# A change to a kernel

A Trainium2 kernel in raw Bass. Each change is traced through the code before it is run; then its result is given, and at the end why.

## The inputs

From the reference program:

~~~python
D_MODEL = 1024
BATCH = 1
SEQ = 128
DEPTH = 2
DEC_BATCH = 1
DEC_SEQ = 512
PAST_LEN = 128
GRID_W = 64
N_MIXERS = 2
N_DA = (DEPTH + 1) // 2
N_MLA = DEPTH // 2
DA_HEADS = 8
DA_HEAD_DIM = 64
DA_V_DIM = 2 * DA_HEAD_DIM
MLA_HEADS = 16
MLA_Q_LORA = 512
MLA_KV_LORA = 256
MLA_NOPE = 64
MLA_ROPE = 32
MLA_QK_DIM = MLA_NOPE + MLA_ROPE
MLA_V_DIM = 64
PEER_HEADS = 8
PEER_N_KEYS = 128
PEER_N_EXPERTS = PEER_N_KEYS * PEER_N_KEYS
PEER_KEY_DIM = 256
PEER_HALF = PEER_KEY_DIM // 2
PEER_TOPK = 16
Q_BLOCK = 128
TOK_BLOCK = 128
ROPE_BASE = 10000.0
EPS = 1e-6
kernel_name = "hybrid_diffattn_mla_peer_prefix_dit_step"
~~~

The reference program's inputs, by name, type and shape:

~~~text
x_prompt: float32 [1, 128, 1024]
x_sample: float32 [1, 512, 1024]
cache_da_k: float32 [1, 1, 128, 16, 64]
cache_da_v: float32 [1, 1, 128, 8, 128]
cache_mla_ckv: float32 [1, 1, 128, 256]
cache_mla_kpe: float32 [1, 1, 128, 32]
c: float32 [1, 1024]
c_ctx: float32 [1024]
norm1: float32 [2, 1024]
norm2: float32 [2, 1024]
ada_w: float32 [2, 1024, 6144]
ada_b: float32 [2, 6144]
da_wq: float32 [1, 1024, 1024]
da_wk: float32 [1, 1024, 1024]
da_wv: float32 [1, 1024, 1024]
da_wo: float32 [1, 1024, 1024]
da_q_norm: float32 [1, 64]
da_k_norm: float32 [1, 64]
da_lq1: float32 [1, 64]
da_lk1: float32 [1, 64]
da_lq2: float32 [1, 64]
da_lk2: float32 [1, 64]
da_subln: float32 [1, 128]
mla_wdq: float32 [1, 1024, 512]
mla_qa_norm: float32 [1, 512]
mla_wuq: float32 [1, 512, 1536]
mla_wdkv: float32 [1, 1024, 288]
mla_kv_norm: float32 [1, 256]
mla_wukv: float32 [1, 256, 2048]
mla_q_norm: float32 [1, 96]
mla_k_norm: float32 [1, 96]
mla_wo: float32 [1, 1024, 1024]
peer_wq: float32 [2, 1024, 2048]
peer_keys: float32 [2, 8, 2, 128, 128]
peer_u: float32 [2, 16384, 1024]
peer_v: float32 [2, 16384, 1024]
~~~

## The kernel

This version passes the check below. Parts that the changes do not touch are left out, as marked.

~~~python
from contextlib import ExitStack
import numpy as np
import concourse.bass as bass
from concourse import mybir
F32 = mybir.dt.float32
F32R = mybir.dt.float32r
U32 = mybir.dt.uint32
F16 = mybir.dt.float16
ALU = mybir.AluOpType
ACT = mybir.ActivationFunctionType
AX = mybir.AxisListType.X
P = 128
D = 1024
DC = D // P
TS, TP, TC = 512, 128, 128
T = TS + TP
TK = T + TC
SEG = ((0, 0, TS), (1, TS, T))
EPS = 1e-6
HDA, DDA, VDA = 8, 64, 128
HM, DN, DR, DV = 16, 64, 32, 64
# ... lines 22 to 29 left out
TB = T // P
BT = 24
TD = 3 * P
GB = (3, 4)
GSLOTS = 6
# ... lines 35 to 40 stand in the diff
N_CHUNKS = 28
def mixed(nc, cst, inp, outs, g_dram, x_dram):
    es = ExitStack()
    sems = {}
    def sem(name):
        if name not in sems:
            sems[name] = es.enter_context(nc.semaphore(name))
        return sems[name]
    def sb(stack, name, shape, dt=F32):
        return stack.enter_context(nc.sbuf_tensor(name, shape, dt))
    xT = sb(es, "xT", [P, DC, T])
    hT = sb(es, "hT", [P, DC, T])
    mod = sb(es, "mod", [P, 2, 48, 2])
    ada_b = sb(es, "ada_b", [P, 2, 48])
    c_in = sb(es, "c_in", [P, DC, 2])
    c_silu = sb(es, "c_silu", [P, DC, 2])
# ... lines 57 to 65 left out
    ring = sb(es, "ring", [P, SLOTS, 4096])
    ps = es.enter_context(nc.psum_tensor("ps", [P, 8, 512], F32))
    ones, ident, rot_da, rot_pe = (consts[:, k, :] for k in range(4))
# ... lines 69 to 74 left out
    def chunk_in(e, j):
        e.wait_ge(sem(f"chunk_in{j % SLOTS}"), 16 * (j // SLOTS + 1))
    def load_chunk(sp, ring, j, read):
        if j - SLOTS in read:
            sp.wait_ge(*read[j - SLOTS])
        sp.dma_start(ring[:, j % SLOTS, :], inp["wts"][j]).then_inc(sem(f"chunk_in{j % SLOTS}"), 16)
    def mod_rows(pe, out, w):
        for dc in range(DC):
            mm = pe.matmul(out, c_silu[:, dc, :], w[:, dc, :], start=dc == 0, stop=dc == DC - 1)
        return mm
    def mod_turn(pe, out, rows):
        for nb in range(rows.shape[-1] // P):
            mm = pe.transpose(out[:, 2 * nb:2 * nb + 2], rows[:, nb * P:(nb + 1) * P], ident[0:2, 0:2])
        return mm
    def add_bias(v, l, k0, k1, src):
        return v.tensor_tensor(mod[:, l, k0:k1, :], src.rearrange("p (k c) -> p k c", c=2),
                               ada_b[:, l, k0:k1].unsqueeze(2).to_broadcast([P, k1 - k0, 2]), ALU.add)
    def scale_norm(v, l, half):
        m = mod[:, l, 24 * half + 8:24 * half + 16, :]
        return v.scalar_tensor_tensor(m, m, 1.0, norms[:, 2 * half + l, :].unsqueeze(2).to_broadcast([P, DC, 2]),
                                      ALU.add, ALU.mult)
    def modulation(ring, lam_in, indT, mrow):
        with nc.Block() as block:
            @block.sync
            def _(sp):
                sp.dma_start(c_in[:], inp["c_in"]).then_inc(sem("c_in"), 16)
                for j in range(SLOTS):
                    sp.dma_start(ring[:, j, :], inp["wts"][j]).then_inc(sem(f"chunk_in{j}"), 16)
                for name, t in (("norms", norms), ("gains", gains), ("lam_in", lam_in),
                                ("consts", consts), ("ada_b", ada_b), ("ind", ind), ("iota", iota),
                                ("xT", xT)):
                    sp.dma_start(t[:], inp[name]).then_inc(sem("inputs_in"), 16)
                sp.dma_start(indT[:], inp["indT"]).then_inc(sem("inputs_in"), 16)
                for j in range(SLOTS, J_WQ + 3):
                    load_chunk(sp, ring, j, {j - SLOTS: (sem("ada_mm"), j - SLOTS + 1)})
            @block.tensor
            def _(pe):
                def turn(j):
                    pe.wait_ge(sem("ada_row"), j + 1)
                    mod_turn(pe, ps[:, 6, 8 * j:8 * j + 8], mrow[:, j % 2, :]).then_inc(sem("ada_t"), 1)
                pe.wait_ge(sem("silu"), 1)
                pe.wait_ge(sem("inputs_in"), 16 * 9)
                for j in range(N_FIRST):
# ... lines 118 to 121 left out
                    mod_rows(pe, ps[0:2, 4 + j % 2, :], w).then_inc(sem("ada_mm"), 1)
# ... lines 123 to 126 left out
            def _(act):
                act.wait_ge(sem("c_in"), 16)
                act.activation(c_silu[:], c_in[:], ACT.Silu).then_inc(sem("silu"), 1)
                act.wait_ge(sem("mod_v"), 4)
                act.activation(lam[:, 0:2], lam[:, 0:2], ACT.Exp).then_inc(sem("silu"), 1)
                for j in range(N_FIRST):
                    act.wait_ge(sem("ada_mm"), j + 1)
                    if j >= 2:
                        act.wait_ge(sem("ada_t"), j - 1)
                    act.copy(mrow[:, j % 2, :], ps[0:2, 4 + j % 2, :]).then_inc(sem("ada_row"), 1)
# ... lines 137 to 139 left out
                s = sem("mod_v")
# ... lines 141 to 161 left out
            def _(act):
                for k in on_act:
                    act.activation(sq[:, k, :], xT[:, k, :], ACT.Square).then_inc(sem(n + "sq"), 1)
                act.wait_ge(sem(n + "mm"), 1)
                act.activation(small[:, 0:TB], ps[:, 0:TB, 0], ACT.Sqrt, bias=eps[:], scale=1.0 / D).then_inc(sem(n + "sd"), 1)
                for k in range(DC):
                    for c, a, b in SEG:
                        act.wait_ge(sem(n + "v"), 4 + 2 * k + c)
                        act.activation(hT[:, k, a:b], hT[:, k, a:b], ACT.Identity,
                                       bias=mod[:, l, 24 * half + k, c:c + 1])
            @block.tensor
            def _(pe):
                for j in range(4):
                    pe.wait_ge(sem(n + "pair"), j + 1)
                    for tb in range(TB):
                        mm = pe.matmul(ps[:, tb, 0:1], sq[:, 2 * j, tb * P:(tb + 1) * P], ones[:, 0:1],
                                       start=j == 0, stop=j == 3)
                mm.then_inc(sem(n + "mm"), 1)
                pe.wait_ge(sem(n + "v"), 3)
                for tb in range(TB):
                    mm = pe.matmul(bank2(6)[:, tb * P:(tb + 1) * P], small[:, 8 + tb:9 + tb].to_broadcast([P, P]), ident,
                                   start=True, stop=True)
                mm.then_inc(sem(n + "bc"), 1)
# ... lines 185 to 201 left out
    def diff_qkv(ring, indT, qT, kT, V, rsq, cos, sin, scr, abuf):
        acc = [scr[:, k, 0:512].rearrange("p (c n) -> p c n", c=2) for k in (0, 3)]
        sd_q, sd_k, turned = scr[0:16, 4, :], scr[0:16, 0, :], scr[:, 5, :]
        V_BANKS = (0, 2, 6, 7)
        with nc.Block() as block:
# ... lines 207 to 223 left out
            def _(pe):
                def column_sums(m):
                    pe.wait_ge(sem("ad_acc"), 2 * DC * (m + 1))
                    for nb in range(2):
                        for c in range(2):
                            at = 256 + 4 * (m // 2) + 2 * nb + c
                            mm = pe.matmul(ps[:, 1 + 2 * (m % 2), at:at + 1], acc[m % 2][:, c, nb * P:(nb + 1) * P],
                                           ones[:, 0:1], start=True, stop=True)
                    mm.then_inc(sem("ad_sum"), 1)
# ... lines 233 to 309 left out
                act.wait_ge(sem("ad_sum"), N_MID)
# ... lines 311 to 316 left out
            def _(pool):
                for m in range(N_MID):
                    if m >= 2:
                        pool.wait_ge(sem("ad_acc"), 2 * DC * (m - 1))
                    pool.dma_start(abuf[:, m % 2, :], inp["ada_mid"][m]).then_inc(sem(f"ada_in{m % 2}"), 16)
            @block.vector
            def _(v):
                def weigh(m):
                    s = sem("ad_acc")
# ... lines 326 to 328 left out
                        v.wait_ge(sem("ad_sum"), m - 1)
                    for dc in range(DC):
                        for c in range(2):
                            a, by = acc[m % 2][:, c, :], c_silu[:, dc, c:c + 1]
# ... lines 333 to 362 left out
                v.wait_ge(sem("ad_sum"), N_MID)
                odd = lambda a: a.rearrange("p (a b k) c -> p b a k c", b=2, k=2)
# ... lines 365 to 368 left out
                                    ALU.add).then_inc(sem("mod_v"), 1)
                v.wait_ge(sem("mod_v"), 11)
                scale_norm(v, 0, 1).then_inc(sem("mod_v"), 1)
# ... lines 372 to 375 left out
    def diff_attention(qT, kT, V, rsq, oT, pr, pT, zall):
# ... lines 377 to 379 left out
        with nc.Block() as block:
            @block.sync
            def _(sp):
                sp.wait_ge(sem("stored"), 32)
            @block.tensor
            def _(pe):
                def scores(w):
                    hd, qb = items[w]
                    for c in range(2):
                        q = qT[64 * c:64 * c + 64, hd, qb * P:(qb + 1) * P]
                        k = kT[64 * c:64 * c + 64, hd, :]
                        if w:
                            pe.wait_ge(sem("da_exp"), 2 * (w - 1) + c + 1)
                        if qb < 4:
                            pe.matmul(ps[:, 2 * c, :], q, k[:, 0:TS], start=True, stop=True)
                            mm = pe.matmul(ps[:, 2 * c + 1, 0:TC], q, k[:, T:TK], start=True, stop=True)
                        else:
                            mm = pe.matmul(ps[:, 2 * c, 0:TP], q, k[:, TS:T], start=True, stop=True)
                        mm.then_inc(sem("da_s"), 1)
# ... lines 399 to 425 left out
            def _(v):
# ... lines 427 to 430 left out
                def at(w, k):
# ... lines 432 to 489 left out
    def diff_out(ring, oT, zall, j0, nxt, sq, rinv, hi, lo, wh, wl):
# ... lines 491 to 493 left out
        with nc.Block() as block:
            @block.sync
            def _(sp):
                read = {j0 + c: (sem(n + "wl"), 4 * (c + 1)) for c in range(2)}
                for j in nxt:
                    load_chunk(sp, ring, j, read)
            @block.tensor
            def _(pe):
                def spread(h):
                    if h >= 2:
                        pe.wait_ge(sem("sub_v"), h - 1)
                    for tb in range(TB):
                        at = tb * HDA + h
# ... lines 507 to 509 left out
                for h in range(HDA):
                    pe.wait_ge(sem("sub_sq"), h + 1)
                    for tb in range(TB):
                        at = tb * HDA + h
# ... lines 514 to 532 left out
                    mm.then_inc(sem(n + "mm"), 1)
# ... lines 534 to 540 left out
                        act.wait_ge(sem(n + "mm"), nb - 1)
# ... lines 542 to 557 left out
            def _(v):
# ... lines 559 to 577 left out
                v.scalar_tensor_tensor(rinv[:], z, VDA * EPS, sums, ALU.mult, ALU.add).then_inc(sem("sub_r"), 1)
# ... lines 579 to 585 left out
                for nb in range(DC):
                    v.wait_ge(sem(n + "mm"), nb + 1)
                    for c, a, b in parts:
                        src = ps[:, 2 * (nb % 4) + a // 320, a % 320:a % 320 + b - a]
                        v.scalar_tensor_tensor(xT[:, nb, a:b], src, mod[:, 0, 16 + nb, c:c + 1],
                                               xT[:, nb, a:b], ALU.mult, ALU.add).then_inc(sem(n + "v"), 1)
                    if nb + 2 < DC:
                        rest_w(nb + 2)
    def out_product(l, ring, oT, j0, nxt, hi, lo, wh, wl):
        n = "wo_"
        parts = ((0, 0, 320), (0, 320, TS), (1, TS, T))
        with nc.Block() as block:
            @block.sync
            def _(sp):
                read = {j0 + c: (sem(n + "wl"), 4 * (c + 1)) for c in range(2)}
                for j in nxt:
                    load_chunk(sp, ring, j, read)
            @block.tensor
            def _(pe):
                for nb in range(DC):
                    pe.wait_ge(sem(n + "wl"), nb + 1)
                    if nb >= 4:
                        pe.wait_ge(sem(n + "v"), 3 * (nb - 3))
                    for c in range(DC):
                        if nb == 0:
                            pe.wait_ge(sem(n + "ol"), c + 1)
                        for w, o in ((wh, hi), (wl, hi), (wh, lo)):
                            for half in range(2):
                                mm = pe.matmul(ps[:, 2 * (nb % 4) + half, 0:320], w[:, nb % 2, c, :],
                                               o[:, c, 320 * half:320 * (half + 1)], start=c == 0 and w is wh and o is hi,
                                               stop=c == DC - 1 and o is lo)
                    mm.then_inc(sem(n + "mm"), 1)
            @block.scalar
            def _(act):
                def round_w(nb):
# ... lines 621 to 624 left out
                        act.wait_ge(sem(n + "mm"), nb - 1)
                    w = ring[:, j % SLOTS, :].rearrange("p (c n) -> p c n", c=DC)
                    act.copy(wh[:, nb % 2], w[:, :, (nb % 4) * P:(nb % 4 + 1) * P]).then_inc(sem(n + "wh"), 1)
                round_w(0)
                for c in range(DC):
                    act.copy(hi[:, c, :], oT[:, c, :]).then_inc(sem(n + "oh"), 1)
# ... lines 631 to 633 left out
            def _(v):
                def rest_w(nb):
                    j = j0 + nb // 4
                    v.wait_ge(sem(n + "wh"), nb + 1)
                    w = ring[:, j % SLOTS, :].rearrange("p (c n) -> p c n", c=DC)
# ... lines 639 to 645 left out
                for nb in range(DC):
                    v.wait_ge(sem(n + "mm"), nb + 1)
                    for c, a, b in parts:
                        src = ps[:, 2 * (nb % 4) + a // 320, a % 320:a % 320 + b - a]
                        v.scalar_tensor_tensor(xT[:, nb, a:b], src, mod[:, l, 16 + nb, c:c + 1],
# ... lines 651 to 659 stand in the diff
                sp.dma_start(cos[:], inp["cos_mla"]).then_inc(sem("mla_in"), 16)
                sp.dma_start(sin[:], inp["sin_mla"]).then_inc(sem("mla_in"), 16)
                sp.dma_start(ckvT[:, :, T:TK], inp["cache_ckv"]).then_inc(sem("mla_in"), 16)
                sp.dma_start(kpeT[:, T:TK], inp["cache_kpe"]).then_inc(sem("mla_in"), 16)
                read = {J_WDKV: (sem("cmp_mm"), 3), J_WDQ: (sem("cmp_mm"), 7)}
# ... lines 665 to 668 left out
                sp.dma_start(outs["ckv"], ckvT[:, :, TS:T]).then_inc(sem("stored"), 16)
                sp.wait_ge(sem("cmp_a"), 5)
                sp.dma_start(outs["kpe"], kpeT[:, TS:T]).then_inc(sem("stored"), 16)
# ... lines 672 to 674 left out
            def _(pe):
                def squares(i):
                    which, nb = parts[i]
# ... lines 678 to 683 stand in the diff
                        chunk_in(pe, j)
                    if i >= 2:
                        pe.wait_ge(sem("cmp_a"), evicted[i - 2])
                    w = ring[:, j % SLOTS, :].rearrange("p (c n) -> p c n", c=DC)
# ... lines 688 to 691 left out
                    mm.then_inc(sem("cmp_mm"), 1)
                    if i >= 1 and parts[i - 1] != ("kv", 2):
                        squares(i - 1)
                    if i == 4:
# ... lines 696 to 702 stand in the diff
                    act.wait_ge(sem("cmp_mm"), i + 1)
                    src = bank2(2 * (i % 2))
                    if i == 2:
                        act.copy(kpeT[:, 0:T], bank2(0, T, DR)).then_inc(sem("cmp_a"), 1)
                        act.wait_ge(sem("cmp_a"), 5)
                        act.wait_ge(sem("mla_in"), 80)
                        act.activation(kpe_rot[:], kpeT[:], ACT.Identity, scale=gains[0:DR, 11:12]).then_inc(sem("kpe_a"), 1)
                        act.activation(kpe_sq[:], kpeT[:], ACT.Square).then_inc(sem("kpe_a"), 1)
                        act.wait_ge(sem("cmp_sq"), 2)
                        act.activation(scr[:, 3, :], bank2(6), ACT.Sqrt, bias=eps[:], scale=1.0 / KL).then_inc(sem("cmp_sd"), 1)
                        continue
                    dst = cqT[:, nb, :] if which == "q" else ckvT[:, nb, 0:T]
                    g = 3 + nb if which == "q" else 7 + nb
                    act.activation(dst, src, ACT.Identity, scale=gains[:, g:g + 1]).then_inc(sem("cmp_a"), 1)
                    if i >= 5:
                        act.wait_ge(sem("cmp_sq"), i - 2)
                    elif i in (3, 4):
                        act.wait_ge(sem("cmp_sq"), 2)
# ... lines 721 to 740 stand in the diff
        wq = ring[:, jq % SLOTS, :].rearrange("p (c n) -> p c n", c=4)
        wk = ring[:, jk % SLOTS, 0:2 * GH * DN].rearrange("p (c n) -> p c n", c=2)
        wv = ring[:, jk % SLOTS, 2 * GH * DN:2 * GH * (DN + DV)].rearrange("p (c n) -> p c n", c=2)
        items = [("rope", 0), ("rope", 1)] + [("k", b) for b in range(4)] + [("q", b) for b in range(4)]
        evicted = [2, 4, 7, 10, 13, 16, 19, 22, 25, 28]
        steps = [0, 1, 2, "turn0", 3, "turn1", 4, 5, 6, 7, 8, 9]
        slot = {step: 2 * (k % 2) for k, step in enumerate(steps)}
        cols = lambda kind: TK if kind == "k" else T
        with nc.Block() as block:
            @block.sync
            def _(sp):
                if g == 0:
                    load_chunk(sp, ring, J_GROUP + 3, {J_GROUP: (sem(n + "mm"), 10)})
                else:
                    load_chunk(sp, ring, J_WO1, {})
                    load_chunk(sp, ring, J_WO1 + 1, {J_GROUP + 2: (sem(n + "mm"), 10)})
            @block.tensor
            def _(pe):
                def squares(i):
                    kind, b = items[i]
                    pe.wait_ge(sem(n + "a"), evicted[i])
# ... lines 762 to 765 left out
                def free(k):
                    before = steps[k - 2]
                    if isinstance(before, int):
                        pe.wait_ge(sem(n + "a"), evicted[before])
                    else:
                        pe.wait_ge(sem(n + "turned"), int(before[-1]) + 1)
                def spread(h):
# ... lines 773 to 777 left out
                    product(pe, bank2(6, TK, DQ), indT[:, 1, h, 0:DQ], scr[0:16, 0, :], True, True).then_inc(sem(n + "bc"), 1)
# ... lines 779 to 789 left out
                for k, i in enumerate(steps):
                    at = slot[i]
                    if k >= 2:
                        free(k)
                    if not isinstance(i, int):
                        b = int(i[-1])
                        pe.wait_ge(sem(n + "a"), evicted[b])
                        product(pe, bank2(at), rot_pe, qp[:, b, :], True, True).then_inc(sem(n + "rot"), 1)
# ... lines 798 to 808 left out
                    mm.then_inc(sem(n + "mm"), 1)
# ... lines 810 to 814 left out
                product(pe, bank2(4, T, 16), ind[:, 2, 7, :], cq_ms[:], False, True).then_inc(sem(n + "sq"), 1)
# ... lines 816 to 828 left out
            def _(act):
                act.copy(kT[DN:DQ, :, :], kpe_rot[:].unsqueeze(1).to_broadcast([DR, GH, TK])).then_inc(sem(n + "kpe"), 1)
                for i, (kind, b) in enumerate(items):
                    m, at = cols(kind), slot[i]
                    act.wait_ge(sem(n + "mm"), i + 1)
# ... lines 834 to 853 left out
            def _(v):
                w = sem(n + "w")
                for b in range(2):
                    turned, at = turns[:, b, :], slot[f"turn{b}"]
# ... lines 858 to 875 left out
    def mla_attention(g, qT, kT, V, rsq, oT, pr, pT):
# ... lines 877 to 881 left out
        with nc.Block() as block:
            @block.sync
            def _(sp):
                if g == 0:
                    for name in sorted(sems):
                        if name.startswith("mh_"):
                            sp.sem_clear(sems[name])
            @block.tensor
            def _(pe):
                def scores(w):
                    h, qb = items[w]
                    q, k, b = qT[0:DQ, h, qb * P:(qb + 1) * P], kT[0:DQ, h, :], 2 * (w % 2)
                    if w >= 2:
                        pe.wait_ge(sem(n_ + "exp"), o + w - 1)
                    if qb < 4:
                        pe.matmul(ps[:, b, :], q, k[:, 0:TS], start=True, stop=True)
                        mm = pe.matmul(ps[:, b + 1, 0:TC], q, k[:, T:TK], start=True, stop=True)
                    else:
                        mm = pe.matmul(ps[:, b, 0:TP], q, k[:, TS:T], start=True, stop=True)
                    mm.then_inc(sem(n_ + "s"), 1)
# ... lines 902 to 952 left out
            def _(act):
# ... lines 954 to 962 left out
                def copies(w):
# ... lines 964 to 968 left out
                    act.copy(pT[:, w % 2, 0:n], bank2(4, n)).then_inc(sem(n_ + "pT"), 1)
# ... lines 970 to 982 left out
    def expert_choice(l, w3, pqT, keysT, selT, rows, gates, steps, sc, s2, cand, c2, vals, idxu, posu, idxp, ranks, posh,
                      shift, fs, first, eq, tabs, sel, mrow):
# ... lines 985 to 989 left out
        one1 = w3[:].rearrange("p (b t n) -> p b t n", b=2, t=16)
        iota_ps = ps[:, 7, 0:P]
        one2 = pqT[:].rearrange("p b i n -> p b i n")
# ... lines 993 to 1017 stand in the diff
                    dst = g_dram[:, :, r * BT:(r + 1) * BT, :].rearrange("g p t k -> p g (t k)")
                    sp.dma_start(dst, stage[:, r % 2].rearrange("p g t k -> p g (t k)")).then_inc(sem(f"gm_out{r % 2}"), 16)
# ... lines 1020 to 1027 stand in the diff
                    j, n = J_PQ[l] + c, 4 * tb + c
                    if tb == 0:
                        chunk_in(pe, j)
                    if n >= 3:
                        pe.wait_ge(sem(n_ + "qa"), n - 2)
                    w = (w3[:] if c == 3 else ring[:, j % SLOTS, :]).rearrange("p (c n) -> p c n", c=DC)
                    for q in range(4):
# ... lines 1035 to 1040 stand in the diff
                    if n == 0:
                        pe.wait_ge(sem("keys_in"), 32 * (l + 1))
                    pe.wait_ge(sem(n_ + "qa"), n + 1)
                    if tb:
                        pe.wait_ge(sem(n_ + "sc"), n - 3)
                    for i in range(4 * c, 4 * c + 4):
                        mm = pe.matmul(ps[:, c, (i % 4) * P:(i % 4 + 1) * P], pqT[:, tb % 2, i, :],
                                       keysT[:, i, :], start=True, stop=True)
                    mm.then_inc(sem(n_ + "s"), 1)
                def turn_sel(tb):
# ... lines 1051 to 1054 left out
                    for k in range(3):
                        src = (sel[:, tb, 0], sel[:, tb, 1], fs[:, tb])[k].rearrange("p h k -> p (h k)")
# ... lines 1057 to 1070 stand in the diff
                    pe.wait_ge(sem("gm_pool"), r + 1)
                    pe.wait_ge(sem("gm_scaled"), r + 1)
                    if r >= 2:
                        pe.wait_ge(sem("gm_g"), r - 1)
                    for t in range(SUB):
# ... lines 1076 to 1086 stand in the diff
                for tb in range(3):
                    turn_sel(tb)
                pe.wait_ge(sem("mod_v"), 14 + 3 * l)
                pe.wait_ge(sem(n_ + "sc"), 4 * TB)
# ... lines 1091 to 1100 stand in the diff
                    tb, c = divmod(n, 4)
                    act.wait_ge(sem(n_ + "qm"), n + 1)
                    act.copy(pqT[:, tb % 2, 4 * c:4 * c + 4, :].rearrange("p c n -> p (c n)"),
                             ps[:, 5 + n % 3, :]).then_inc(sem(n_ + "qa"), 1)
                def score(n):
                    tb, c = divmod(n, 4)
                    act.wait_ge(sem(n_ + "s"), n + 1)
                    if tb >= 2 and c == 0:
                        act.wait_ge(sem(n_ + "v"), (tb - 2) * AT_SUB + AT_IDX)
                    act.copy(sc[:, tb % 2, 4 * c:4 * c + 4, :].rearrange("p c n -> p (c n)"), ps[:, c, :])\
                       .then_inc(sem(n_ + "sc"), 1)
                def tables(tb):
                    act.wait_ge(sem(n_ + "v"), tb * AT_SUB + AT_RANKS)
                    for k, src in enumerate((ranks[:], idxp[:, 1:HC:2, 1:17])):
                        act.copy(tabs[:, k], src.unsqueeze(3).to_broadcast([P, HP, 16, 16])).then_inc(sem(n_ + "tab"), 1)
                def late_row(h):
# ... lines 1117 to 1123 stand in the diff
                def evict_sel(tb):
                    act.wait_ge(sem(n_ + "t"), tb + 1)
                    act.copy(selT[:, :, tb * P:(tb + 1) * P], ps[:, 5, 0:3 * P].rearrange("p (k t) -> p k t", k=3))\
                       .then_inc(sem(n_ + "selT"), 1)
                def scaled(r):
                    act.wait_ge(sem("gm_eq"), r + 1)
                    for t in range(DIRECT, DIRECT + SCALED):
                        at = act.activation(one2[:, r % 2, t, :], one2[:, r % 2, t, :], ACT.Identity,
                                            scale=selT[:, 2, r * SUB + t:r * SUB + t + 1])
                    at.then_inc(sem("gm_scaled"), 1)
                def evict_g(r):
# ... lines 1135 to 1138 left out
                    src = ps[:, b:b + 3, :].rearrange("p b (t n) -> p (b t) n", t=4)\
                        .rearrange("p t (g k) -> p t g k", k=NG)
# ... lines 1141 to 1150 stand in the diff
                    if n % 4 == 0 and n >= 8:
                        exps(n // 4 - 2)
                    if n in MATS:
                        tables(MATS.index(n))
                for h in early[4:11]:
                    late_row(h)
                tables(TB - 1)
                for h in early[11:]:
                    late_row(h)
                act.copy(iota_ps, iota[:]).then_inc(sem("gm_iota"), 1)
                evict_sel(0)
                evict_sel(1)
                exps(TB - 1)
                evict_sel(2)
                for r in range(STEPS + 1):
                    if r < STEPS:
# ... lines 1167 to 1174 stand in the diff
                    t0 = r * SUB
                    pool.wait_ge(sem(n_ + "selT"), (t0 + SUB - 1) // P + 1)
                    if r >= 2:
                        pool.wait_ge(sem("gm_mm"), r - 1)
                    for t in range(DIRECT + SCALED, SUB):
                        last = pool.tensor_scalar(one2[:, r % 2, t, :], iota[:], selT[:, 1, t0 + t:t0 + t + 1],
                                                  selT[:, 2, t0 + t:t0 + t + 1], ALU.is_equal, ALU.mult)
                    last.then_inc(sem("gm_pool"), 1)
            @block.vector
            def _(v):
# ... lines 1185 to 1188 left out
                def finish(tb):
                    f = sem(n_ + "f")
                    v.wait_ge(sem(n_ + "exp"), tb + 1)
                    v.tensor_reduce(small[:, HP:2 * HP], fs[:, tb], AX, ALU.add).then_inc(f, 1)
# ... lines 1193 to 1198 left out
                def lookups(tb):
# ... lines 1200 to 1207 left out
                    for e, n in enumerate((128, 64, 32)):
                        v.wait_ge(d, k + 3 + e)
                        v.tensor_tensor(eq4[:, :, :, 0:n], eq4[:, :, :, 0:n], eq4[:, :, :, n:2 * n], ALU.add).then_inc(d, 1)
# ... lines 1211 to 1217 left out
                def choose(tb):
                    q, k = tb % 2, tb * AT_SUB
                    for c in range(4):
# ... lines 1221 to 1227 left out
                        for i in lists:
                            v.match_replace(s2[:, i, :], vals[:, i, 0:8], sc[:, q, i, :], NEG).then_inc(s, 1)
# ... lines 1230 to 1233 left out
                        for i in lists:
                            v.max(vals[:, i, 8:16], s2[:, i, :]).then_inc(s, 1)
                        k += 8
                        done(k)
                        for i in lists:
                            v.max_index(idxu[:, i, 8:16], vals[:, i, 8:16], s2[:, i, :]).then_inc(s, 1)
# ... lines 1240 to 1289 left out
                def gate_step(r):
# ... lines 1291 to 1296 left out
                    v.tensor_tensor(one2[:, r % 2, DIRECT:DIRECT + n],
                                    selT[:, 1, t0 + DIRECT:t0 + DIRECT + n].unsqueeze(2).to_broadcast([P, n, P]),
                                    iota_ps.unsqueeze(1).to_broadcast([P, n, P]), ALU.is_equal).then_inc(sem("gm_eq"), 1)
# ... lines 1300 to 1302 left out
                    v.tensor_tensor(one1[:, r % 2, 0:SUB], selT[:, 0, t0:t0 + SUB].unsqueeze(2).to_broadcast([P, SUB, P]),
                                    iota_ps.unsqueeze(1).to_broadcast([P, SUB, P]), ALU.is_equal)\
# ... lines 1305 to 1308 left out
                v.tensor_copy(first[:], steps[:, 0:2, :].rearrange("p a (s k) -> p a s k", s=16)).then_inc(sem(n_ + "off0"), 1)
                v.wait_ge(sem(n_ + "off0"), 1)
# ... lines 1311 to 1330 stand in the diff
        NI = 2 * P
        flat = hT[:].rearrange("p k n -> p (k n)")
# ... lines 1333 to 1341 left out
        with nc.Block() as block:
            @block.sync
            def _(sp):
                for q in range(2):
                    sp.wait_ge(sem(f"gm_out{q}"), 16 * 8)
                for i in range(N):
                    s = i % 2
                    if i >= 2:
                        sp.wait_ge(sem(n_ + "ul"), NE * (i - 1))
                        sp.dma_start(rawu[:, s, :], inp["u"][l, i]).then_inc(sem(n_ + f"u_in{s}"), 16)
# ... lines 1352 to 1359 left out
                    sp.dma_start(rawv[:, s, :], inp["v"][l, i]).then_inc(sem(n_ + f"v_in{s}"), 16)
                sp.wait_ge(sem(n_ + "acc"), NI - 2)
# ... lines 1362 to 1368 left out
            def _(pool):
                for m in range(NI):
                    b, j = divmod(m, P)
                    if m >= GSLOTS:
                        pool.wait_ge(sem(n_ + "acc"), m - GSLOTS + 1)
                    c = b * P + j
                    pool.indirect_dma_start(out=slots[m % GSLOTS], out_offset=None, in_=inp[f"uv{l}"],
                                            in_offset=bass.IndirectOffsetOnAxis(ap=rows[:, c:c + 1], axis=0))\
                        .then_inc(sem(f"row_in{m % GSLOTS}"), 16)
# ... lines 1378 to 1499 left out
            def _(v):
# ... lines 1501 to 1535 left out
                            v.tensor_scalar(y, x, w, None, ALU.mult).then_inc(sem(n_ + "acc"), 1)
                        else:
                            v.wait_ge(sem(n_ + "acc"), m - 1)
                            v.scalar_tensor_tensor(y, x, w, y, ALU.mult, ALU.add).then_inc(sem(n_ + "acc"), 1)
                    if (2 * n + 2) % P == 0:
                        v.wait_ge(sem(n_ + "acc"), 2 * n + 2)
# ... lines 1542 to 1568 left out
                for dc in range(DC):
                    v.wait_ge(sem(n_ + "yt"), dc + 1)
                    for c, a, b in SEG:
                        v.scalar_tensor_tensor(xT[:, dc, a:b], bank2(2 * ((dc + 3) % 4))[:, a:b], mod[:, l, 40 + dc, c:c + 1],
                                               xT[:, dc, a:b], ALU.mult, ALU.add).then_inc(sem(n_ + "x"), 1)
# ... lines 1574 to 1595 left out
    with es:
        with ExitStack() as st:
# ... lines 1598 to 1601 left out
            with ExitStack() as sa:
# ... lines 1603 to 1606 left out
                with ExitStack() as s2:
                    cos, sin = sb(s2, "cos_da", [P, T]), sb(s2, "sin_da", [P, T])
# ... lines 1609 to 1616 left out
        with ExitStack() as st:
            indT = sb(st, "indT_mla", [16, 2, 8, P])
            with nc.Block() as block:
                @block.sync
                def _(sp):
                    for name in sorted(sems):
                        if name.startswith(("ch_", "gm_", "ex_", "norm", "wo_")):
                            sp.sem_clear(sems[name])
                    sp.dma_start(indT[:], inp["indT"]).then_inc(sem("mla_in"), 16)
                    for j in range(J_WDQ, J_WDQ + 2):
                        load_chunk(sp, ring, j, {})
            with ExitStack() as s2:
                norm(1, 0, sb(s2, "sq_mla", [P, DC, T]))
            with ExitStack() as sa:
                cqT = sb(sa, "cqT", [P, 4, T])
                ckvT = sb(sa, "ckvT", [P, 2, TK])
                kpeT, kpe_sq, kpe_rot = (sb(sa, name, [DR, TK]) for name in ("kpeT", "kpe_sq", "kpe_rot"))
# ... lines 1634 to 1640 stand in the diff
                    with ExitStack() as s2:
                        mla_heads(g, ring, indT, cqT, ckvT, kpe_sq, kpe_rot, cq_ms, qT, kT, V, rsq, cos, sin,
                                  sb(s2, f"scr_m{g}", [16, 2, TK]), sb(s2, f"xk{g}", [P, 2, TK]), hT[:, 4:6, :], hT[:, 6:8, :])
                    with ExitStack() as s2:
                        mla_attention(g, qT, kT, V, rsq, hT, sb(s2, f"pr_m{g}", [P, 3, 1, T]), sb(s2, f"pT_m{g}", [P, 2, T]))
            with ExitStack() as s2:
                out_product(1, ring, hT, J_WO1, range(J_PQ[1], J_PQ[1] + 3), sb(s2, "oh1", [P, DC, T], F32R),
                            sb(s2, "ol1", [P, DC, T], F32R), sb(s2, "woh1", [P, 2, DC, P], F32R),
                            sb(s2, "wol1", [P, 2, DC, P], F32R))
# ... lines 1650 to 1652 left out
            def _(sp):
                sp.wait_ge(sem("stored"), 128)
LAM_INIT = 0.8 - 0.6 * float(np.exp(-0.3 * 0))
OUTS = {"y": (P, DC, T), "da_k": (P, HDA, TP), "da_v": (TP, HDA * VDA), "ckv": (P, 2, TP), "kpe": (DR, TP)}
def rope_tables():
# ... lines 1658 to 1661 left out
    for rows, width, first, d in ((64, T, 0, 64), (DR, TK, 0, DR)):
        cos, sin = np.ones((rows, width), f), np.zeros((rows, width), f)
# ... lines 1664 to 1688 left out
def kernel(**inputs):
# ... lines 1690 to 1695 left out
    wts = [chunked(a["ada_w"][0])[:N_FIRST]]
# ... lines 1697 to 1733 left out
    both = np.zeros((P, P), f)
# ... lines 1735 to 1769 left out
    inp = {k: nc.dram_tensor("in_" + k, arrays["in_" + k].shape, F32, kind="ExternalInput").ap() for k in sent}
# ... lines 1771 to 1781 left out
~~~

## The check

Each version is built for the chip and then run in the instruction-level simulator with its race detector on. The run must end, and the outputs must be finite and agree with the reference within bounds. A version can fail by a data race, a semaphore race, a deadlock, NaN or inf, wrong values, a read of memory that it has not written, or a refusal by the build. The simulator fills memory that was never written with NaN and refuses most reads of bytes that still belong to an earlier tile.

## Change 1, to the kernel above

~~~diff
--- before.py
+++ after.py
@@ -35,6 +35,7 @@
 NEG = -3.0e38
 SLOTS = 3
 N_FIRST, N_MID, N_LATE = 4, 16, 24
+N_CHOICE, N_COMPRESS = 12, 8
 J_WQ, J_WK, J_WV, J_WO0 = 4, 6, 8, 10
 J_PQ = (12, 24)
 J_WDQ, J_WDKV, J_GROUP, J_WO1 = 16, 17, 18, 22
@@ -651,9 +652,11 @@
                                                xT[:, nb, a:b], ALU.mult, ALU.add).then_inc(sem(n + "v"), 1)
                     if nb + 2 < DC:
                         rest_w(nb + 2)
-    def mla_compress(ring, cqT, ckvT, kpeT, kpe_sq, kpe_rot, cq_ms, cos, sin, scr):
+    def mla_compress(ring, cqT, ckvT, kpeT, kpe_sq, kpe_rot, cq_ms, cos, sin, scr, abuf, acc):
         parts = [("kv", nb) for nb in range(3)] + [("q", nb) for nb in range(4)]
         evicted = [2, 4, 5, 7, 9, 11, 13]
+        late = range(N_MID, N_MID + N_COMPRESS)
+        SUMS = {1: late[0:1], 2: late[1:2], 3: late[2:3], 4: late[3:4], 6: late[4:6]}
         with nc.Block() as block:
             @block.sync
             def _(sp):
@@ -678,6 +681,14 @@
                     pe.wait_ge(sem("cmp_a"), evicted[i])
                     product(pe, bank2(4 if which == "q" else 6), ones, scr[:, 1 + i % 2, :], nb == 0,
                             nb == (3 if which == "q" else 1)).then_inc(sem("cmp_sq"), 1)
+                def column_sums(m):
+                    pe.wait_ge(sem("ad_acc"), 2 * DC * (m + 1))
+                    for nb in range(2):
+                        for c in range(2):
+                            at = 256 + 4 * (m - N_MID) + 2 * nb + c
+                            mm = pe.matmul(ps[:, 1, at:at + 1], acc[:, m % 2, c, nb * P:(nb + 1) * P],
+                                           ones[:, 0:1], start=True, stop=True)
+                    mm.then_inc(sem("ad_sum"), 1)
                 for i, (which, nb) in enumerate(parts):
                     j = J_WDQ if which == "q" else J_WDKV
                     if nb == 0:
@@ -696,7 +707,11 @@
                         pe.wait_ge(sem("kpe_a"), 1)
                         pe.wait_ge(sem("cmp_sd"), 1)
                         product(pe, bank2(6, TK, DR), rot_pe[0:DR, 0:DR], kpe_rot[:], True, True).then_inc(sem("kpe_mm"), 1)
+                    for m in SUMS.get(i, ()):
+                        column_sums(m)
                 squares(6)
+                for m in late[6:8]:
+                    column_sums(m)
             @block.scalar
             def _(act):
                 for i, (which, nb) in enumerate(parts):
@@ -721,20 +736,49 @@
                     act.activation(scr[:, 1 + i % 2, :], src, ACT.Square).then_inc(sem("cmp_a"), 1)
                 act.wait_ge(sem("cmp_sq"), 6)
                 act.activation(cq_ms[:], bank2(4), ACT.Identity, bias=eps[:], scale=1.0 / QL)
+            @block.gpsimd
+            def _(pool):
+                for m in late:
+                    pool.wait_ge(sem("ad_acc"), 2 * DC * (m - 1))
+                    pool.dma_start(abuf[:, m % 2, :], inp["ada_late"][m - N_MID + N_CHOICE])\
+                        .then_inc(sem(f"ada_in{m % 2}"), 16)
             @block.vector
             def _(v):
+                def weigh(m):
+                    s = sem("ad_acc")
+                    w = abuf[:, m % 2, :].rearrange("p (c n) -> p c n", c=DC)
+                    v.wait_ge(sem(f"ada_in{m % 2}"), 16 * (m // 2 + 1))
+                    v.wait_ge(sem("ad_sum"), m - 1)
+                    for dc in range(DC):
+                        for c in range(2):
+                            a, by = acc[:, m % 2, c, :], c_silu[:, dc, c:c + 1]
+                            if dc == 0:
+                                v.tensor_scalar(a, w[:, dc, :], by, None, ALU.mult).then_inc(s, 1)
+                            else:
+                                v.wait_ge(s, 2 * DC * m + 2 * (dc - 1) + c + 1)
+                                v.scalar_tensor_tensor(a, w[:, dc, :], by, a, ALU.mult, ALU.add).then_inc(s, 1)
                 s = sem("cmp_v")
+                for m in late[0:3]:
+                    weigh(m)
                 v.wait_ge(sem("cmp_sd"), 1)
                 v.reciprocal(scr[:, 3, :], scr[:, 3, :]).then_inc(s, 1)
                 v.wait_ge(s, 1)
                 for nb in range(2):
                     v.tensor_tensor(ckvT[:, nb, 0:T], ckvT[:, nb, 0:T], scr[:, 3, :], ALU.mult).then_inc(s, 1)
                 turned = scr[0:DR, 4:6, :].rearrange("p a n -> p (a n)")[:, 0:TK]
+                weigh(late[3])
                 v.wait_ge(sem("kpe_mm"), 1)
                 v.tensor_tensor(turned, bank2(6, TK, DR), sin[0:DR, :], ALU.mult).then_inc(s, 1)
                 v.tensor_tensor(kpe_rot[:], kpe_rot[:], cos[0:DR, :], ALU.mult).then_inc(s, 1)
                 v.wait_ge(s, 5)
                 v.tensor_tensor(kpe_rot[:], kpe_rot[:], turned, ALU.add).then_inc(s, 1)
+                for m in late[4:8]:
+                    weigh(m)
+                v.wait_ge(sem("ad_sum"), N_MID + N_COMPRESS)
+                add_bias(v, 1, 2 * N_CHOICE, 2 * (N_CHOICE + N_COMPRESS), ps[:, 1, 256:256 + 4 * N_COMPRESS])\
+                    .then_inc(sem("mod_v"), 1)
+                v.wait_ge(sem("mod_v"), 15)
+                scale_norm(v, 1, 1).then_inc(sem("mod_v"), 1)
     def mla_heads(g, ring, indT, cqT, ckvT, kpe_sq, kpe_rot, cq_ms, qT, kT, V, rsq, cos, sin, scr, xk, qp, turns):
         n = "mh_"
         jq, jk = J_GROUP + 2 * g, J_GROUP + 2 * g + 1
@@ -993,25 +1037,23 @@
         stage = ring[:, 1:3, 0:GROUPS * BT * NG].rearrange("p b (g t k) -> p b g t k", g=GROUPS, t=BT)
         SUB, DIRECT, SCALED = 12, 2, 6
         STEPS = TD // SUB
-        early, gated = ((range(0, 13), range(13, 20)), (range(20, N_LATE), range(0)))[l]
-        GATED_AT = {3 + 4 * k: h for k, h in enumerate(gated)}
-        LAST_GATED = 7 + 4 * (len(gated) - 1)
+        early = (range(0, N_CHOICE), range(N_CHOICE, N_LATE - N_COMPRESS))[l]
         halves = xT[:].rearrange("p k n -> p (k n)")[:, 0:4096].rearrange("p (s c n) -> p s c n", s=2, c=DC)
         with nc.Block() as block:
             @block.sync
             def _(sp):
                 chunk_in(sp, J_PQ[l])
-                sp.dma_start(w3[:], inp["wts"][J_PQ[l] + 3]).then_inc(sem(f"chunk_in{J_PQ[l] % SLOTS}"), 16)
                 sp.dma_start(keysT[:], inp["keysT"][l]).then_inc(sem("keys_in"), 16)
                 sp.dma_start(steps[:], inp["steps"]).then_inc(sem("keys_in"), 16)
+                sp.dma_start(w3[:], inp["wts"][J_PQ[l] + 3]).then_inc(sem(f"chunk_in{J_PQ[l] % SLOTS}"), 16)
                 sp.dma_start(x_dram, xT[:]).then_inc(sem("x_away"), 16)
                 sp.wait_ge(sem("x_away"), 16 * (l + 1))
                 def half_in(h):
                     if h >= 2:
                         sp.wait_ge(sem("late_mm"), h - 1)
-                    sp.dma_start(halves[:, h % 2].rearrange("p c n -> p (c n)"), inp["ada_late"][h])\
+                    sp.dma_start(halves[:, h % 2].rearrange("p c n -> p (c n)"), inp["ada_late"][h + l * N_COMPRESS])\
                         .then_inc(sem(f"late_in{h % 2}"), 16)
-                for h in [*early, *gated[0:2]]:
+                for h in early:
                     half_in(h)
                 for r in range(STEPS // 2):
                     sp.wait_ge(sem("gm_g"), 2 * (r + 1))
@@ -1020,8 +1062,6 @@
                     if r == STEPS // 2 - 4:
                         for i in range(2):
                             sp.dma_start(ring[:, 0, i * NE * D:(i + 1) * NE * D], inp["u"][l, i]).then_inc(sem(f"ex_u_in{i}"), 16)
-                    if r >= 2 and r % 2 == 0 and 1 + r // 2 < len(gated):
-                        half_in(gated[1 + r // 2])
             @block.tensor
             def _(pe):
                 def project(tb, c):
@@ -1035,6 +1075,8 @@
                         for dc in range(DC):
                             mm = pe.matmul(ps[:, 5 + n % 3, q * P:(q + 1) * P], w[:, dc, q * P:(q + 1) * P],
                                            hT[:, dc, tb * P:(tb + 1) * P], start=dc == 0, stop=dc == DC - 1)
+                        if q == 1 and n:
+                            scores((n - 1) // 4, (n - 1) % 4)
                     mm.then_inc(sem(n_ + "qm"), 1)
                 def scores(tb, c):
                     n = 4 * tb + c
@@ -1057,14 +1099,14 @@
                         mm = pe.transpose(ps[:, 5, k * P:(k + 1) * P], src, ident)
                     mm.then_inc(sem(n_ + "t"), 1)
                 def late_turn(h):
-                    b, at = (4, h - early[0]) if h in early else (6, h - gated[0])
+                    at = h - early[0]
                     pe.wait_ge(sem("late_row"), h + 1)
-                    mod_turn(pe, ps[:, b, 384 + 4 * at:388 + 4 * at], mrow[:, h % 2, :]).then_inc(sem("late_t"), 1)
+                    mod_turn(pe, ps[:, 4, 384 + 4 * at:388 + 4 * at], mrow[:, h % 2, :]).then_inc(sem("late_t"), 1)
                 def late_half(h):
-                    if h not in (early[0], *gated[0:1]):
+                    if h != early[0]:
                         late_turn(h - 1)
                     pe.wait_ge(sem(f"late_in{h % 2}"), 16 * (h // 2 + 1))
-                    mod_rows(pe, ps[0:2, 4 if h in early else 6, 0:256], halves[:, h % 2]).then_inc(sem("late_mm"), 1)
+                    mod_rows(pe, ps[0:2, 4, 0:256], halves[:, h % 2]).then_inc(sem("late_mm"), 1)
                 def gate_step(r):
                     b = 3 * (r % 2)
                     pe.wait_ge(sem("gm_one"), r + 1)
@@ -1076,11 +1118,9 @@
                         mm = pe.matmul(ps[:, b + t // 4, (t % 4) * P:(t % 4 + 1) * P], one1[:, r % 2, t, :],
                                        one2[:, r % 2, t, :], start=True, stop=True)
                     mm.then_inc(sem("gm_mm"), 1)
-                for n in range(4 * TB + 1):
-                    if n < 4 * TB:
-                        project(n // 4, n % 4)
-                    if n:
-                        scores((n - 1) // 4, (n - 1) % 4)
+                for n in range(4 * TB):
+                    project(n // 4, n % 4)
+                scores(TB - 1, 3)
                 for h in early:
                     late_half(h)
                 late_turn(early[-1])
@@ -1091,10 +1131,6 @@
                 pe.wait_ge(sem(n_ + "selT"), 3)
                 for r in range(STEPS):
                     gate_step(r)
-                    if r in GATED_AT:
-                        late_half(GATED_AT[r])
-                    if gated and r == LAST_GATED:
-                        late_turn(gated[-1])
             @block.scalar
             def _(act):
                 def query(n):
@@ -1117,7 +1153,7 @@
                     act.wait_ge(sem("late_mm"), h + 1)
                     if h >= 2:
                         act.wait_ge(sem("late_t"), h - 1)
-                    act.copy(mrow[:, h % 2, :], ps[0:2, 4 if h in early else 6, 0:256]).then_inc(sem("late_row"), 1)
+                    act.copy(mrow[:, h % 2, :], ps[0:2, 4, 0:256]).then_inc(sem("late_row"), 1)
                 def exps(tb):
                     act.wait_ge(sem(n_ + "v"), (tb + 1) * AT_SUB)
                     act.activation(fs[:, tb], fs[:, tb], ACT.Exp).then_inc(sem(n_ + "exp"), 1)
@@ -1141,10 +1177,10 @@
                     dst = stage[:, q, :, (r % 2) * SUB:(r % 2 + 1) * SUB, :].rearrange("p g t k -> p t g k")
                     act.copy(dst, src).then_inc(sem("gm_g"), 1)
                 for n in range(4 * TB + 1):
+                    if n:
+                        score(n - 1)
                     if n < 4 * TB:
                         query(n)
-                    if n:
-                        score(n - 1)
                     if n == 4 * TB:
                         for h in early[0:4]:
                             late_row(h)
@@ -1167,8 +1203,6 @@
                         scaled(r)
                     if r:
                         evict_g(r - 1)
-                    if r - 2 in GATED_AT:
-                        late_row(GATED_AT[r - 2])
             @block.gpsimd
             def _(pool):
                 for r in range(STEPS):
@@ -1311,20 +1345,14 @@
                 for tb in range(TB):
                     choose(tb)
                 finish(TB - 1)
-                def late_bias(group, bank):
-                    k0, k1 = 2 * group[0], 2 * group[-1] + 2
-                    v.wait_ge(sem("late_t"), group[-1] + 1)
-                    add_bias(v, 1, k0, k1, ps[:, bank, 384:384 + 2 * (k1 - k0)]).then_inc(sem("mod_v"), 1)
-                late_bias(early, 4)
+                k0 = 2 * (early[0] + l * N_COMPRESS)
+                v.wait_ge(sem("late_t"), early[-1] + 1)
+                add_bias(v, 1, k0, k0 + 2 * len(early), ps[:, 4, 384:384 + 4 * len(early)]).then_inc(sem("mod_v"), 1)
                 if l == 0:
                     v.wait_ge(sem("mod_v"), 13)
                     scale_norm(v, 1, 0).then_inc(sem("mod_v"), 1)
                 for r in range(STEPS):
                     gate_step(r)
-                if l == 0:
-                    late_bias(gated, 6)
-                    v.wait_ge(sem("mod_v"), 15)
-                    scale_norm(v, 1, 1).then_inc(sem("mod_v"), 1)
     def experts(l, rows, gates, hs, ht, Us, Vs, Gt, rawu, rawv, Ws, gbuf, act4):
         n_ = "ex_"
         N = P // NE
@@ -1634,7 +1662,8 @@
                 cq_ms = sb(sa, "cq_ms", [P, T])
                 cos, sin = sb(sa, "cos_mla", [P, TK]), sb(sa, "sin_mla", [P, TK])
                 with ExitStack() as s2:
-                    mla_compress(ring, cqT, ckvT, kpeT, kpe_sq, kpe_rot, cq_ms, cos, sin, sb(s2, "scr_c", [P, 6, T]))
+                    mla_compress(ring, cqT, ckvT, kpeT, kpe_sq, kpe_rot, cq_ms, cos, sin, sb(s2, "scr_c", [P, 6, T]),
+                                 sb(s2, "abuf_c", [P, 2, 2048]), sb(s2, "acc_c", [P, 2, 2, 256]))
                 qT, kT = sb(sa, "qTm", [P, GH, T]), sb(sa, "kTm", [P, GH, TK])
                 V = sb(sa, "Vm", [P, 6, GH * DV])
                 for g in range(2):
~~~

### Trace

1. The hunks, in order.
   - Constants: `N_CHOICE, N_COMPRESS = 12, 8`.
   - `mla_compress`: gains `abuf`, `acc` and `SUMS`. PE `column_sums` writes bank 1 from column 256, Pool loads `ada_late`, and DVE gets `weigh`, `add_bias` and `scale_norm`. Semaphores: `ada_in0/1`, `ad_acc`, `ad_sum`, `mod_v`.
   - `expert_choice`: the `gated` halves go, and `early` becomes 0..11 and 12..15. The `w3` load moves behind `keysT`. `scores` moves inside `project`, ACT runs `score` before `query`, and only bank 4 holds late rows.
   - The call site allocates `abuf_c` [P,2,2048] and `acc_c` [P,2,2,256].

2. Do the modulation columns still cover 0..47 of layer 1?
   - Choice l=0 takes halves 0..11, so k = 0..23.
   - Compression loads `inp["ada_late"][m - N_MID + N_CHOICE]`, m = 16..23, halves 12..19. It adds bias at k = 24..39.
   - Choice l=1 loads h + 8 for h = 12..15, halves 20..23, with `k0` = 2*(12+8) = 40.
   - `scale_norm(v, 1, 1)` reads 32..39 after compression's bias is in. Coverage is complete.

3. `mod_v` values. `diff_qkv` waits 11 and then increments to 12. Choice l=0 makes 13, waits 13 and makes 14. Compression makes 15, waits 15 and makes 16. Choice l=1 makes 17, and PE waits `14 + 3 * l` = 17. The removed gated block gave 15 and 16 earlier, so the sequence is kept.

4. Continued counters in compression. The printed clear list holds `ch_`, `gm_`, `ex_`, `norm` and `wo_`, so `ad_acc` stays at 16*16 = 256, `ad_sum` at 16 and each `ada_in` at 128.
   - m=16: Pool waits 240 and `weigh` waits `ada_in0` >= 144. Its first product needs no earlier value, and its step dc=1, c=0 waits 257, the dc=0 increment. `column_sums` waits 272.
   - m=18: Pool waits 272, so all reads of slot 0 by m=16 are done. `weigh` waits `ad_sum` >= 17, so PE has finished with `acc` slot 0.
   - m=23: `ada_in1` reaches 192 and `ad_acc` reaches 384.
   The buffers are safe.

5. Can compression deadlock? DVE runs weigh 16, 17, 18 before `cmp_sd`. Weigh 18 needs sum 16, which PE issues after part 1. ACT gives `cmp_sd` after `cmp_sq` >= 2, and `squares(1)` comes after part 2's product, before sum 17. Sum 18 needs weigh 18, already free to run. Sum 19 needs weigh 19, which follows the `ckvT` scaling and not `kpe_mm`. Sums 20 and 21 come after part 6, and 22 and 23 after `squares(6)`. Every wait has an earlier independent producer.

6. Does `start=True` on the sums spoil another accumulation? The Trainium skill's PSUM page says such a matmul clears bits over the whole bank in the written quadrants, not data. The sums run after a part's product has ended, and `squares` accumulates in banks 4-5 or 6-7. Bank 1 holds no open group, so values stand.

7. Is bank 1 free of ACT whenever a sum writes it? ACT uses `src = bank2(2 * (i % 2))`, so even parts sit in the pair from bank 0. The body of `bank2` is left out, but its uses with 640 and 768 columns need two 512-column banks, so bank 1 holds the tail of parts 0, 2, 4 and 6. Sums use columns 256..287, disjoint in bytes. The PSUM page says two engines on one bank and quadrant collide even at disjoint columns.
   - After part 1: `squares(0)` waits `cmp_a` >= 2, so ACT is done with part 0. Sum 16 is safe.
   - After part 2: PE increments `cmp_mm` to 3, `squares(1)` waits `evicted[1]` = 4, and then `column_sums(17)` waits only `ad_acc` >= 288. Meanwhile ACT, released by `cmp_mm` >= 3, runs `act.copy(kpeT[:, 0:T], bank2(0, T, DR))`, which raises `cmp_a` to 5. Nothing in PE's path awaits 5.

8. Could `ad_acc` >= 288 imply that copy indirectly? DVE's weigh 17 depends on Pool's DMA and `ad_sum` >= 16, a count already there. Neither depends on ACT's part 2. The copy reads partitions 0..31, and the sum writes all 128 partitions of bank 1, so quadrant 0 is shared. The pair is unordered.

9. The remaining sums.
   - After part 3, `squares(2)` is skipped, and part 3 waited only `evicted[1]` = 4, so sum 18 is also unordered with the `kpeT` copy.
   - After part 4, `squares(3)` waits 7, and `kpe_a` and `cmp_sd` concern part 2. ACT's Identity and Square on part 4 raise `cmp_a` to 8 and 9, awaited by nobody before sum 19. That read covers all four quadrants.
   - After part 6, `squares(5)` waits 11, while ACT reads part 6 up to 13. Sums 20 and 21 write bank 1 in that span.
   - Sums 22 and 23 follow `squares(6)`, which waits 13, and are safe. DVE's bias read waits `ad_sum` >= 24, also safe.

10. The choice reorder. PE `scores(n-1)` inside project n waits `qa` >= n, from query(n-1), which needs only product n-1. ACT then runs score(n-1), query(n). At n=1, score(0) needs `s` >= 1, issued midway through project 1. Project 3 waits `qa` >= 1. At score index 4 PE waits `sc` >= 1. The last scores come after the loop, where ACT's n=20 trip takes them. Banks 0..3 against 5..7 keep these apart. No cycle appears.

11. Late rows in bank 4: `late_half(h)` first runs `late_turn(h-1)`, which waits `late_row` >= h, so ACT has copied the row out. Twelve halves end at column 432 of 512. `late_in` continues by parity across the two layers. The `w3` load keeps its semaphore and its `chunk_in` gate.

12. Weighing: counters, columns and order of waits hold everywhere except bank 1 in `mla_compress`. There PE writes and ACT reads share bank and quadrant with no ordering after parts 2, 3, 4 and 6. Since bytes are disjoint, values could survive where only byte overlap is compared, which is the main doubt. The forecast is a PSUM bank conflict, first at sum 17 against the `kpeT` copy or at sum 19 against part 4.

Verdict before the run: it fails with a data race (chance of passing: 24 in 100).

### Result

The version failed with a data race.

~~~text
PsumBankConflict: PSUM bank conflict (core 0): Activation READ(ps) and the earlier PE WRITE(ps) both use PSUM bank 1, partitions 0-31, and nothing orders them: the earlier instruction is PE instruction #8245 and engine Activation is only synchronized with PE instructions through #8239.
Prior Instruction I-19901 :  PE Matmult out=[dt.float32@ps_set+775:[[4096, 128], [1, 1]]] in=[dt.float32@consts_set:[[512, 128], [1, 1]], dt.float32@acc_c_set+896:[[1024, 128], [1, 128]]] start_tensor_calc=True stop_tensor_calc=True tile_size=(128, 128) tile_position=(0, 0)  update:S[ad_sum]++1
Current Instruction I-20026 : ACT TensorCopy wait:S[cmp_mm]>=3 out=[dt.float32@kpeT_set:[[768, 32], [1, 640]]] in=[dt.float32@ps_set:[[4096, 32], [1, 640]]]  update:S[cmp_a]++1
~~~

## Trying a fix

Step 7 found this: `ps_set+775` is bank 1, column 263, and `acc_c_set+896` is slot 1, so the write is sum 17's last matmul. The reader, `cmp_mm`>=3, is the `kpeT` copy. Step 9's sums need the same missing wait on `cmp_a`.

~~~diff
--- before.py
+++ after.py
@@ -708,4 +708,6 @@
                         pe.wait_ge(sem("cmp_sd"), 1)
                         product(pe, bank2(6, TK, DR), rot_pe[0:DR, 0:DR], kpe_rot[:], True, True).then_inc(sem("kpe_mm"), 1)
+                    if i in SUMS:
+                        pe.wait_ge(sem("cmp_a"), evicted[i - i % 2])
                     for m in SUMS.get(i, ()):
                         column_sums(m)
~~~

The waits are `cmp_a` 2, 5, 5, 9 and 13 after parts 1, 2, 3, 4 and 6, so each sum follows ACT's last read of bank 1. ACT's next read there waits for a later `cmp_mm`. No cycle appears: ACT's part 6 needs `cmp_sq` 4, given by `squares(4)` before part 6's sums. Left-out lines and a second fault hidden behind this one, in the reordered choice, remain the risk. Chance of passing: 85 in 100.

The patched version passed the check.

The run confirms that the five waits clear the conflict without a deadlock; the version was not run on a chip. The patch cures the fault. It gives up PE work beside ACT's eviction after parts 2, 4 and 6; after part 1 the wait in `squares(0)` already covers it, and after part 3 the patch's own wait behind part 2 does. "Step 9's sums need the same missing wait" is too wide: 22 and 23 already follow `squares(6)`, which awaits 13.

## Why change 1 failed

The deciding rule, from the message and the Trainium skill's PSUM page, is that unordered accesses by two engines conflict per bank and quadrant, even at disjoint columns.

Before the change PE wrote a part's bank pair only with that part's product, from part 2 on behind `pe.wait_ge(sem("cmp_a"), evicted[i - 2])`. Sums 17 to 21 wrote bank 1 again without awaiting ACT's read of the last product there.

A chip is exposed too: that page measured `PSUM_COLLISION` and mostly wrong read data when such accesses overlap in time. This kernel was not run on a chip.

The trace in hindsight. The forecast was right. Steps 7 and 8 decided it, and both hold: sum 17 waits only `ad_acc` >= 288, and no path leads from the `kpeT` copy to it.

The result settles two doubts: the body of `bank2`, left out and inferred in step 7, does give 640 contiguous columns from bank 0; and the checker compares banks and quadrants, so the disjoint bytes weighed in step 12 do not excuse the pair. The further conflicts of step 9 (sums 18, 19, 20 and 21) are not named by the message, and no run tested them alone. In the patched version those sums follow `cmp_a` at 5, 9, 13 and 13.

To carry over. When extra matmuls are slotted into a loop whose PSUM banks another engine evicts, check that waits order each one before or after every access of the other engine to that bank and quadrant, even where the columns are disjoint.
